# A change to a kernel

A Trainium2 kernel in raw Bass. Each change is traced through the code before it is run; then its result is given, and at the end why.

## The inputs

From the reference program:

~~~python
D_MODEL = 2048
BATCH = 1
SEQ = 256
DEPTH = 2
DEC_BATCH = 8
DEC_SEQ = 1
PAST_LEN = 256
PAGE_SIZE = 128
HS = 64
D_A = D_MODEL // 2
H_A = D_A // HS
R_W = 64
R_A = 64
R_V = 32
GN_EPS = 64e-5
HD = 64
D_B = D_MODEL // 2
H_B = D_B // HD
G_KV = 4
R_Q = H_B // G_KV
KV_W = G_KV * HD
CMP_LEN = 32
CMP_STRIDE = 16
CMP_HID = 128
SEL_LEN = 64
N_TOP = 16
WIN = 512
Q_BLOCK = 32
NUM_BUCKETS = 32
MAX_DIST = 128
SCALE = HD ** -0.5
A_COLS = 4 * D_A + R_W + R_A
B_COLS = 2 * D_B + 6 * KV_W + 3 * H_B
IN_COLS = A_COLS + B_COLS + 2 * D_MODEL
ALPHA = (2 * DEPTH) ** 0.25
BETA = (8 * DEPTH) ** -0.25
LN_EPS = 1e-5
NEG = -1e30
kernel_name = 'hybrid_rwkv7_nsa_decoder_step'
~~~

The reference program's inputs, by name, type and shape:

~~~text
x_prompt: float32 [1, 256, 2048]
x_sample: float32 [8, 1, 2048]
cache_kv: float32 [2, 20, 128, 4, 4, 64]
cache_win_kv: float32 [2, 8, 256, 2, 4, 64]
state_wkv: float32 [2, 8, 16, 64, 64]
state_shift: float32 [2, 8, 4224]
page_table: int32 [8, 2]
w_in: float32 [2, 2048, 11952]
mu_shift: float32 [2, 4224]
rw_w0: float32 [2, 1024]
rw_w2: float32 [2, 64, 1024]
rw_a0: float32 [2, 1024]
rw_a2: float32 [2, 64, 1024]
rw_kk: float32 [2, 1024]
rw_ka: float32 [2, 1024]
rw_rk: float32 [2, 16, 64]
rw_gn_g: float32 [2, 1024]
rw_gn_b: float32 [2, 1024]
rw_v0: float32 [1, 1024]
rw_v1: float32 [1, 1024, 32]
rw_v2: float32 [1, 32, 1024]
cmp_w1: float32 [2, 2, 2048, 128]
cmp_b1: float32 [2, 2, 128]
cmp_w2: float32 [2, 2, 128, 64]
cmp_b2: float32 [2, 2, 64]
rel_bias: float32 [32, 16]
w_up_a: float32 [2, 1024, 2048]
w_up_b: float32 [2, 1024, 2048]
w_out: float32 [2, 2048, 2048]
ln_g: float32 [2, 2048]
ln_b: float32 [2, 2048]
~~~

## The kernel

This version passes the check below. Parts that the changes do not touch are left out, as marked.

~~~python
import math
from contextlib import ExitStack
import numpy as np
import concourse.bass as bass
from concourse import mybir
F32 = mybir.dt.float32
I32 = mybir.dt.int32
ALU = mybir.AluOpType
ACT = mybir.ActivationFunctionType
AX = mybir.AxisListType
P = 128
D = 2048
KT = D // P
SEQ, NB = 256, 8
T = SEQ + NB
DEPTH = 2
HD = 64
NG, NH = 4, 16
# ... lines 19 to 22 left out
C = 64
NCH = SEQ // C
NPAIR = 8
NQUAD = NPAIR // 2
LEVELS = 5
NBLK = 15
NSQ = NB + 1
CMP_N = 2 * NSQ * 16
# ... lines 31 to 34 left out
TAIL_COL = GL_COL + 48
# ... lines 36 to 51 left out
STRICT, INCL, LV0, EYE, LV0T = 0, 1, 2, 8, 9
# ... lines 53 to 60 left out
N_TILES = len(TILES)
# ... lines 62 to 84 left out
for level in range(1, LEVELS + 1):
# ... lines 86 to 97 left out
def plan():
    upto = {}
    for L in range(DEPTH):
        first = L * N_TILES * KT
# ... lines 102 to 116 left out
def constants():
# ... lines 118 to 120 left out
    lv = []
# ... lines 122 to 125 left out
    rows = np.stack([p >= 31, p >= 0], 1)
# ... lines 127 to 134 left out
        for it, names in enumerate(rounds):
# ... lines 136 to 144 left out
def hybrid_trunk(nc, ins, outs):
# ... lines 146 to 148 left out
    with ExitStack() as ctx:
# ... lines 150 to 153 left out
        XT = sb("XT", [P, KT, T])
        H = sb("H", [P, H_TILES, T])
# ... lines 156 to 164 left out
        VF = sb("VF", [P, 8, T])
        VT = sb("VT", [P, 3, 4 * P])
# ... lines 167 to 192 left out
        PB = ctx.enter_context(nc.psum_tensor("PB", [P, 8, 512], F32))
        def cm(i, n=1):
            return CM[:, i * P:(i + n) * P]
        def small(i, n=1):
            return CM[:, SMALL_C + i * C:SMALL_C + (i + n) * C]
# ... lines 198 to 211 left out
        AR = take(P, 2 * NCH, 2 * C).rearrange("p q (x n) -> p q x n", x=2)
        BT, KTT, VS, GP = take(P, 2, SEQ), take(P, 2, SEQ), take(P, 2, T), take(P, 2 * NCH, C + 1)
        ST = take(P, 4, C).rearrange("p (i w) n -> p i w n", w=2)
# ... lines 215 to 223 left out
        G4 = take(P, 4 * NCH, 2, C)
        at_xx = used[0]
        XX, YY, LM = take(P, 4 * NCH, C), take(P, 2 * NCH, C), take(P, 2 * NCH, C)
        TOK = take(P, 6, NCH * C).rearrange("p (i w) (c n) -> p i w c n", w=2, n=C)
        LT = take(P, 2 * NCH, C)
        RS, US, STD = take(P, 2, C), take(P, 2, C), take(P, 2, C)
# ... lines 230 to 266 left out
        flat = lambda a: a[:, :, :].rearrange("p t n -> p (t n)")
# ... lines 268 to 280 left out
        OS1, OS3, OS2, OS4 = (block_of(flat(TOEP), i * BLK * P) for i in range(4))
        FA, FB = flat(VT)[:, 0:2 * T], flat(VT)[:, 2 * T:4 * T]
        FM = [FA, FB]
        FU = [flat(VT)[:, 4 * T + h * HALF:4 * T + (h + 1) * HALF] for h in range(2)]
# ... lines 285 to 300 left out
        S = {}
# ... lines 302 to 304 left out
        lv = range(1, LEVELS + 1)
        ch = range(NCH)
        steps("idle", 1, v="zero")
        steps("par", 1, v="om half ka eps")
        steps("low", DEPTH, v=" ".join(f"kk{i}" for i in range(8)) + " max rs kn kn2", a=lambda L: " ".join(f"sq{i}" for i in range(8)) + " lo" + (" vv" if L else "") + " sqrt", t=lambda L: ("vv " if L else "") + "ss bc bc2")
        steps("rw", DEPTH * NQUAD,
# ... lines 311 to 317 stand in the diff
        steps("rs", DEPTH, t="vec y", v="vec " + " ".join(f"m1{h} sa{h} w{h} m2{h} s1{h} m3{h} s2{h} m4{h} y{h}" for h in range(2)) + " y2 out")
        steps("gn", DEPTH, t="mu mu2 var bc bc2", v="yc yc2 eps rs yn yn2 aff bon sz out", a="sq sq2 tanh sqrt")
        steps("cm", DEPTH * 2, a="ctx th", t="h out", v="x0 x x2 x3 x4 g out")
        steps("cb", DEPTH, t="sc pt", v="zero add max sub sum rc cg ok ps", a="exp pt")
        steps("sc", DEPTH * UNITS, t="s0 s1 s", v="add max", a="exp")
        steps("pv", DEPTH * UNITS, t="pt0 pt1 o", v="rc cg ps", a="pt0 pt1")
        steps("po", DEPTH * UNITS, v="o")
        steps("as", DEPTH, t="sc0 sc1 pt n o tr", a="exp pt os", v="zero q gm gsr add max rc cg ps back")
# ... lines 326 to 328 left out
        steps("mm", DEPTH * MAINS, v=lambda it: "mixa mixb" if it % MAINS < KV_PAIR else "")
# ... lines 330 to 339 left out
        steps("ln", DEPTH, t="head hvar mu var", v=" ".join(f"sum{i}" for i in range(1, HEAD)) + " hm hc0 sum12 sum13 hc1 hc2 ycb0 ycb1 d e yca0 yca1 rs yn0 yn1 yn2 yca2 yn3 yn4 "
              + " ".join(f"aff{i}" for i in range(SPLIT, KT)), a="hq0 hq1 hq2 hv sq0 sq1 sqrt " + " ".join(f"aff{i}" for i in range(SPLIT)))
        parts = [(0, 1), (1, 4), (4, 8), (8, 12), (12, 16)]
        stores = [(0, 3), (3, 6), (6, 9), (9, 12), (12, 16)]
        def step(key, it, name):
            return S[key].sem, S[key].value[it, name]
# ... lines 346 to 350 left out
        def mark(key, it, ins, name):
            S[key].done(ins, it, name)
# ... lines 353 to 360 left out
        def projected(eng, L, kind, i=0):
# ... lines 362 to 519 left out
        def _(po):
# ... lines 521 to 553 left out
            for L in range(DEPTH):
# ... lines 555 to 558 left out
                nc.gpsimd.memset(flat(VT)[:, :], 0.0)
                mark("yl_p", L, nc.gpsimd.memset(YL[3][:, :, :], 0.0), "zero")
                dma(TOEP[:, :, :], toep, d_toep)
                for hq in range(NQUAD):
                    po.wait_ge(*step("rw_v", L * NQUAD + hq, f"s{NCH - 1}"))
                    for w in range(2):
                        dma(win_old[L, 2 * hq + w], c_win[L, 2 * hq + w], st_win)
                        dma(wkv_prompt[L, 2 * hq + w], ST[:, NCH % 2, w, :], st_wkv)
                all_projected(po, L, "q", 7)
                po.wait_ge(*step("mm_v", L * MAINS + KV_PAIR - 1, "mixb"))
                dma(shift_t[L], SHO[:, :, :], st_shift)
                dma(kv_t[L], H[:, KV0:KV0 + 12, :], st_kv)
                if L + 1 < DEPTH:
                    po.wait_ge(*step("rw_t", (L + 1) * NQUAD - 1, "low"))
                    dma(WA2[:, :], lora[L + 1], d_lora)
                before(po, "rw_t", (L + 1) * NQUAD)
                po.wait_ge(*step("rw_a", (L + 1) * NQUAD - 1, f"o{NCH - 1}"))
                po.wait_ge(st_wkv, (L + 1) * NPAIR * 16)
                halves = [slice(h * C // 2, (h + 1) * C // 2) for h in range(2)]
                for h, i in enumerate(halves):
                    dma(S4[:, i, :], states[L, :, i, :], d_state[h])
                def load_pages(kd):
                    for b in range(NB):
                        for pg in range(2):
# ... lines 583 to 587 left out
                for h, i in enumerate(halves):
# ... lines 589 to 623 left out
                for g in range(1, BOTH):
# ... lines 625 to 629 left out
                    if GATES <= g < OUTS:
                        wa, wb = UWA[g % 2], UWB[g % 2]
                        half = lambda a, k: a[:, :, k * QK * P:(k + 1) * QK * P]
                        two = lambda a: a.rearrange("p (h k) n -> p h (k n)", h=2)
# ... lines 634 to 647 left out
        def _(pe):
# ... lines 649 to 652 left out
            def project(*place):
                while at[0] < UPTO[place]:
# ... lines 655 to 664 left out
                    rows, bank, start, stop = slice(0, P), 6 + s, k == 0, k == KT - 1
                    x = XT[:, k, :]
                    if kind == "gl":
                        rows, start, stop = slice(k % 2 * C, k % 2 * C + C), k < 2, k >= KT - 2
# ... lines 669 to 695 left out
            def main_pair(L, m):
# ... lines 697 to 699 left out
                first, second = PB[:, 2 + m % 2 * 2, :], PB[:, 3 + m % 2 * 2, :]
# ... lines 701 to 734 left out
            def gate_pair(L, g):
# ... lines 736 to 738 left out
                first, second = PB[:, 2 + g % 2 * 2, :], PB[:, 3 + g % 2 * 2, :]
# ... lines 740 to 773 left out
            def up_pair(L, i):
# ... lines 775 to 778 left out
                first, second = ([PB[:, 4 * h + 2 * (g % 2) + i, :] for h in range(2)] for i in range(2))
# ... lines 780 to 815 left out
            def out_pair(L, j, begin, end):
# ... lines 817 to 820 left out
                first, second = PB[:, 4 + j % 2 * 2, :], PB[:, 5 + j % 2 * 2, :]
# ... lines 822 to 825 left out
                for unit in order[begin:end]:
# ... lines 827 to 839 left out
                    elif product == 1:
                        if k == 0:
                            pair_loaded(pe, L, g, 1)
                        ins = mm(b, w[1][:, k, :], H[:, BLK + k, t0], start=False, stop=k == BLK - 1, skip_group_check=True)
# ... lines 844 to 848 left out
                    elif product == 3:
                        ins = mm(d, OS1[:, k, :], OT[:, 0, k, :], start=False, stop=k == BLK - 1, skip_group_check=True)
                    elif product == 4:
# ... lines 852 to 855 left out
                        ins = mm(a, OS2[:, k, :], OT[:, 1, k, :], start=False, stop=k == BLK - 1, skip_group_check=True)
                    elif product == 5:
# ... lines 858 to 860 left out
                        ins = mm(c, w[3][:, k, :], OT[:, 3, k, :], start=False, stop=k == BLK - 1, skip_group_check=True)
                    else:
                        if k == 0:
                            pe.wait_ge(*step("os_v", sums, "s4"))
                        ins = mm(d, OS4[:, k, :], H[:, BLK + k, t1], start=False, stop=k == BLK - 1, skip_group_check=True)
                    if k == BLK - 1 and product in (1, 3, 4, 5, 6):
# ... lines 867 to 880 stand in the diff
                    main_pair(L, m)
                    if m == NORM_PAIR:
                        if L == 0:
# ... lines 884 to 889 left out
                        for k in range(8):
                            pe.wait_ge(*step("low_a", L, f"sq{k}"))
                            rows, sel = to_row(k)
                            ins = mm(PB[rows, 0, 0:T], sel, SQ[:, k, :], start=k < 4, stop=k >= 4)
# ... lines 894 to 896 left out
                for k in range(6):
                    rows, sel = from_row(k)
                    ins = mm(PB[:, k, 0:T], sel, RN[rows, :], start=True, stop=True)
# ... lines 900 to 902 left out
                for k in range(6, 8):
                    rows, sel = from_row(k)
                    ins = mm(PB[:, k - 6, 0:T], sel, RN[rows, :], start=True, stop=True)
                mark("low_t", L, ins, "bc2")
                for hq in range(NQUAD):
                    it = L * NQUAD + hq
                    def wait(*pairs):
                        for key, name in pairs:
                            pe.wait_ge(*step(key, it, name))
                    if hq == 0:
                        pe.wait_ge(d_lora, 16 * (L + 1))
                        pe.wait_ge(*step("low_v", L, "kn2"))
# ... lines 915 to 921 stand in the diff
                        ins = mm(PB[:, 2 + w, 0:T], WA2[C:P, cols], TLO[C:P, :], start=True, stop=True)
                        if L:
                            ins = mm(PB[:, 4 + w, 0:T], V2W[:, cols], VV1[:, :], start=True, stop=True)
                    mark("rw_t", it, ins, "low")
                    project(L, hq, "low")
                    wait(("rw_v", "rk"), ("rw_a", "th"))
                    for w in range(2):
                        ins = mm(PB[:, w, 0:T], cm(BLOCK), RK[:, w, :], start=True, stop=True)
                    mark("rw_t", it, ins, "bon")
                    project(L, hq, "bon")
                    wait(("rw_v", "kt"),)
# ... lines 933 to 974 stand in the diff
                            else:
                                ins = mm(PB[low(ra), 0, q * C:q * C + 32], LM[up(oa), q, 32:C], XX[up(oa), q, 0:32], start=True, stop=True)
                            if j < LEVELS:
                                ins = beside(j, q, ra)
                        mark("rw_t", it, ins, f"y{j}")
                        project(L, hq, f"y{j}")
                        wait(("rw_a", f"y{j}"),)
                        for q in range(2 * NCH):
                            cols = slice(q * 32, q * 32 + 32)
                            if j < LEVELS:
                                for ra in both:
                                    mm(packed_half(PB[other(ra), 4, cols], j), XX[ra, 2 * NCH + q, :], left(YL[j - 1][ra, q, :], j), start=True, stop=True)
                            for ra in both:
                                if j < LEVELS:
                                    ins = mm(packed_half(PB[ra, 5, cols], j), YL[j - 1][ra, q, :], right(XX[ra, 2 * NCH + q, :], j), start=True, stop=True)
                                else:
                                    ins = mm(PB[up(ra), 5, q * C + 32:q * C + C], YY[low(ra), q, 0:32], XX[low(ra), 2 * NCH + q, 32:C],
                                             start=True, stop=True)
                        mark("rw_t", it, ins, f"z{j}")
                        project(L, hq, f"z{j}")
                    wait(("rw_v", "st"))
                    for c in ch:
                        pairs = [(w, slice((w * NCH + c) * C, (w * NCH + c + 1) * C)) for w in range(2)]
                        if c:
# ... lines 999 to 1009 stand in the diff
                        project(L, hq, f"u{c}")
# ... lines 1011 to 1021 stand in the diff
                        mark("rw_t", it, ins, f"o{c}")
# ... lines 1023 to 1029 stand in the diff
                for n, t in enumerate((6, 7, 10, 11)):
                    projected(pe, L, "kv", t)
                    if n:
                        pe.wait_ge(*step("mixv_a", L, f"v{n - 1}"))
# ... lines 1034 to 1062 left out
                for k in range(8):
                    if k == 6:
                        pe.wait_ge(*step("gn_a", L, "sq2"))
                    rows, sel = to_row(k)
# ... lines 1067 to 1070 left out
                for k in range(6):
                    rows, sel = from_row(k)
# ... lines 1073 to 1076 left out
                for k in range(6, 8):
                    rows, sel = from_row(k)
# ... lines 1079 to 1113 left out
                for u in range(UNITS):
                    for t in range(2):
                        for e in range(2):
                            col = (u * 2 + t) * 16
# ... lines 1118 to 1120 left out
                def scores(u):
# ... lines 1122 to 1124 left out
                    first, second = slice(0, P), slice(P, SEQ)
# ... lines 1126 to 1145 left out
                for u in range(UNITS):
# ... lines 1147 to 1170 left out
                    col = (u % 2) * 256
# ... lines 1172 to 1179 left out
                    rows = slice(32 * r, 32 * r + NBLK)
# ... lines 1181 to 1214 left out
                for odd in range(2):
# ... lines 1216 to 1222 left out
                    for m in range(NB // 2):
                        b = 2 * m + odd
                        rows = slice(32 * m, 32 * m + NBLK)
# ... lines 1226 to 1251 left out
                for k in range(HEAD):
                    pe.wait_ge(*step("ln_a", L, f"hq{k // 4}"))
                    rows = slice(32 * (k % 4), 32 * (k % 4) + 32)
# ... lines 1255 to 1273 left out
        def _(sc):
            act = nc.scalar.activation
            at = [0]
            def copy(out, in_):
                return act(out, in_, ACT.Copy)
# ... lines 1279 to 1281 left out
            def take_out(*place):
                while (at[0] + 1) * KT <= UPTO[place]:
# ... lines 1284 to 1296 left out
                    elif kind == "gl":
                        copy(H[:, t, :], psum).then_inc(tile_out[s], 1)
# ... lines 1299 to 1305 left out
            for L in range(DEPTH):
# ... lines 1307 to 1309 left out
                for m in range(MAINS):
                    it = L * MAINS + m
                    first, second, f = PB[:, 2 + m % 2 * 2, :], PB[:, 3 + m % 2 * 2, :], FM[m % 2]
# ... lines 1313 to 1341 left out
                for hq in range(NQUAD):
                    it = L * NQUAD + hq
                    hp = 2 * hq
                    def wait(*pairs):
                        for key, name in pairs:
                            sc.wait_ge(*step(key, it, name))
                    before(sc, "rw_v", it)
                    before(sc, "rw_t", it)
                    if hq == 0:
                        sc.wait_ge(*step("low_v", L, "kn2"))
                    wait(("rw_t", "low"))
                    for i, col in enumerate((W0H, A0H, V0H)[:2 + L]):
                        for w in range(2):
                            bias = PD[:, L, col + hp + w:col + hp + w + 1]
                            ins = act(TH[:, i, w, :], PB[:, 2 * i + w, 0:T], ACT.Tanh, bias=bias, scale=0.5)
                    mark("rw_a", it, ins, "th")
                    wait(("rw_v", "cum"), ("rw_v", "one"))
                    cs = CS.rearrange("p w (c n) -> p (w c) n", n=C)
                    act(GP[:, :, 1:C + 1], cs, ACT.Exp)
                    act(GI[:, :, :], CS[:, :, :], ACT.Exp, scale=-1.0)
                    vec = lambda i: SV[:, i, hp * 8:hp * 8 + 16].rearrange("p (w b) -> p w b", b=NB)
                    mark("rw_a", it, act(vec(1), LW[:, :, SEQ:T], ACT.Exp), "exp")
                    wait(("rw_v", "kp"))
                    vs = VS if L else VF[:, hp:hp + 2, :]
                    copy(vec(0), H[:, hp:hp + 2, SEQ:T])
                    copy(vec(2), KP[:, :, SEQ:T])
                    copy(vec(4), KN[:, hp:hp + 2, SEQ:T])
                    copy(vec(5), BB[:, :, SEQ:T])
                    take_out(L, hq, "low")
                    if L:
                        wait(("rw_v", "vm"))
                    mark("rw_a", it, copy(vec(3), vs[:, :, SEQ:T]), "sv")
# ... lines 1374 to 1384 stand in the diff
                        if j < LEVELS:
                            sc.wait_ge(*step("yl_p", L, "zero"))
                            y = left(YL[j - 1].rearrange("p q n -> p (q n)"), j)
                            mark("rw_a", it, copy(y, packed_half(PB[:, 0, 0:256], j)), f"y{j}")
# ... lines 1389 to 1406 stand in the diff
                before(sc, "rw_t", (L + 1) * NQUAD)
                before(sc, "rw_v", (L + 1) * NQUAD)
                mark("mix_a", L, copy(SG[:, :], H[C:C + 48, GL, :]), "half")
                sc.wait_ge(*step("mix_v", L, "gl"))
                mark("mix_a", L, act(SG[:, :], SG[:, :], ACT.Tanh, scale=0.5), "tanh")
                def stage_rows(kd):
                    for g in range(NG):
                        tile = H[(g % 2) * HD:(g % 2) * HD + HD, KV0 + 2 * kd + g // 2, 0:SEQ].rearrange(
                            "p (a i j two) -> p two a j i", two=2, j=8, i=8)
                        for par in range(2):
                            ins = copy(CTX[par * HD:par * HD + HD, 2 * NB:2 * NSQ, :, 8 * g:8 * g + 8], tile[:, par])
# ... lines 1418 to 1420 left out
                for n in range(4):
                    sc.wait_ge(*step("mix_t", L, f"v{n}"))
                    copy(VT[:, 0:2, n * P:n * P + P], PB[:, 2, 0:SEQ].rearrange("p (t n) -> p t n", n=P))
                    ins = copy(VT[0:NB, 2, n * P:n * P + P], PB[0:NB, 2, SEQ:SEQ + P])
# ... lines 1425 to 1429 left out
                mark("mix_a", L, copy(GT.rearrange("p a b -> p (a b)"), PB[:, 4, 0:96]), "gates")
                sc.wait_ge(*step("mix_t", L, "pick"))
                mark("mix_a", L, copy(GS.rearrange("p a b -> p (a b)"), PB[:, 5, 0:24]), "pick")
# ... lines 1433 to 1503 left out
                for odd in range(2):
# ... lines 1505 to 1508 left out
                    for m in range(NB // 2):
                        rows = slice(32 * m, 32 * m + NBLK)
# ... lines 1511 to 1518 left out
                for g in range(GATES):
                    it = L * GATES + g
                    first, second, f = PB[:, 2 + g % 2 * 2, :], PB[:, 3 + g % 2 * 2, :], FM[g % 2]
# ... lines 1522 to 1530 left out
                for g in range(UPS):
# ... lines 1532 to 1536 left out
                    first, second = ([PB[:, 4 * h + 2 * (g % 2) + i, 0:HALF] for h in range(2)] for i in range(2))
# ... lines 1538 to 1570 left out
        def _(ve):
            tt, ts, stt = nc.vector.tensor_tensor, nc.vector.tensor_scalar, nc.vector.scalar_tensor_tensor
            cp, red, recip = nc.vector.tensor_copy, nc.vector.tensor_reduce, nc.vector.reciprocal
            at, mixed = [0], [0]
            def spread(a, *shape):
                return a.broadcast_to(list(shape))
            def mix(*place):
                while (at[0] + 1) * KT <= UPTO[place]:
# ... lines 1579 to 1588 left out
                    ve.wait_ge(scaled, mixed[0])
                    cp(SHO[:, t, :], PB[:, 6 + s, SEQ - 1:T])
                    stt(dest[:, 1:SEQ], PB[:, 6 + s, 0:SEQ - 1], mu, dest[:, 1:SEQ], ALU.mult, ALU.add)
                    stt(dest[:, SEQ:T], SHT[:, L, t, :], mu, dest[:, SEQ:T], ALU.mult, ALU.add).then_inc(tile_out[s], 1)
# ... lines 1593 to 1625 left out
            def main_pairs(L):
                for m in range(MAINS):
                    it = L * MAINS + m
                    first, second, f = PB[:, 2 + m % 2 * 2, :], PB[:, 3 + m % 2 * 2, :], FM[m % 2]
                    ve.wait_ge(*step("mp_a", it, "c"))
                    mark("mp_v", it, tt(f[:, 0:HALF], f[:, 0:HALF], first[:, HALF:T], ALU.add), "f11")
# ... lines 1632 to 1649 left out
                    mark("mp_v", it, tt(f[:, T + HALF:2 * T], f[:, T + HALF:2 * T], FU[m % 2], ALU.add), "y")
                    ve.wait_ge(*step("mp_t", it, "st4"))
                    mark("mp_v", it, tt(f[:, HALF:HALF + T].rearrange("p (a n) -> p a n", n=HALF),
                                        second[:, 0:T].rearrange("p (a n) -> p a n", n=HALF),
# ... lines 1654 to 1660 stand in the diff
            mark("par_v", 0, ts(PD[:, :, V0H:V0H + 8], PT[:, :, PV0:PV0 + 8], 0.5, None, ALU.mult), "half")
            mark("par_v", 0, ts(PD[:, :, KA1:KA1 + 8], PT[:, :, PKA:PKA + 8], -1.0, 1.0, ALU.mult, ALU.add), "ka")
            mark("par_v", 0, nc.vector.memset(PD[:, :, EPS:EPS + 1], 4 * LN_EPS), "eps")
            for L in range(DEPTH):
# ... lines 1665 to 1684 left out
                for hq in range(NQUAD):
                    it = L * NQUAD + hq
                    hp = 2 * hq
                    def wait(*names):
                        for n in names:
                            key, name = n if isinstance(n, tuple) else ("rw_v", n)
                            ve.wait_ge(*step(key, it, name))
                    def v(name, ins):
                        mark("rw_v", it, ins, name)
# ... lines 1694 to 1698 left out
                    vs = VS if L else VF[:, pair, :]
                    projected(ve, L, "r", hp + 1)
                    wait(("rw_a", "th"))
# ... lines 1702 to 1722 left out
                    wait(("rw_a", "exp"))
# ... lines 1724 to 1727 left out
                    for w in range(2):
                        q = slice(w * NCH, w * NCH + NCH)
                        ins = tt(AR[:, q, 1, :], q4(rr[:, w, 0:SEQ]), GP[:, q, 1:C + 1], ALU.mult)
                    v("rt", ins)
                    v("bt", tt(BT[:, :, :], BB[:, :, 0:SEQ], GI[:, :, :], ALU.mult))
                    v("kt", tt(KTT[:, :, :], KP[:, :, 0:SEQ], GI[:, :, :], ALU.mult))
                    if L:
                        v("vd", tt(TMP[:, :, :], VF[:, pair, :], H[:, hp + V0:hp + V0 + 2, :], ALU.subtract))
# ... lines 1736 to 1738 left out
                        v("vm", tt(VS[:, :, :], H[:, hp + V0:hp + V0 + 2, :], TMP[:, :, :], ALU.add))
                        wait("vm")
                    mix(L, hq, "low")
                    wait(("rw_t", "bon"))
                    v("bon", tt(H[:, hp + K0:hp + K0 + 2, :], PB[:, 0:2, 0:T], vs, ALU.mult))
                    mix(L, hq, "bon")
                    wait(("rw_t", "a1"), ("rw_a", "sv"), "kt")
                    for w in range(2):
                        masked = [(slice(0, P), slice(0, P), 0), (slice(0, C), slice(C, P), 1), (slice(C, P), slice(0, C), 1)]
                        for rows, psum_rows, i in masked:
                            ins = tt(G4[rows, (2 * w + i) * NCH:(2 * w + i) * NCH + NCH].rearrange("p q x n -> p q (x n)"),
                                     PB[psum_rows, 2 + 2 * w + i, :].rearrange("p (c n) -> p c n", n=P),
                                     spread(small(STRICT, 2)[psum_rows].unsqueeze(1), rows.stop - rows.start, NCH, P), ALU.mult)
                        v(f"g4{w}", ins)
                    wait("g41")
                    xt = XX[:, 2 * NCH:4 * NCH, :]
                    lt = G4.rearrange("p (w i c) x n -> p w i c x n", w=2, i=2)[:, :, 0, :, 0, :]
                    by_pair = lambda a: a.rearrange("p (w c) n -> p w c n", w=2)
                    level = lambda m: spread(small(m).unsqueeze(1).unsqueeze(1), P, 2, NCH, C)
# ... lines 1758 to 1764 stand in the diff
                    v("lm1", tt(LM[:, :, :], LT[:, :, :], eight(LV0 + 1), ALU.mult))
                    for name in ("a1", "tok"):
                        mix(L, hq, name)
                    for j in range(1, LEVELS + 1):
                        wait(("rw_t", f"y{j}"))
                        if j < LEVELS:
                            v(f"lm{j + 1}", tt(LM[:, :, :], LT[:, :, :], eight(LV0 + j + 1), ALU.mult))
                        mix(L, hq, f"y{j}")
                        wait(("rw_t", f"z{j}"))
# ... lines 1774 to 1778 left out
                        if j < LEVELS:
                            m, n = 2 ** j, 2 * NCH * C
                            xs = ARENA[:, at_xx:at_xx + 2 * (n + m)].rearrange("p (a n) -> p a n", a=2)[:, :, 0:n]
                            xs = xs.rearrange("p a (b two m) -> p a b two m", two=2, m=m)[:, :, :, 0, :]
                            v(f"z{j}", tt(xs, xs, PB[:, 4:6, 0:256].rearrange("p a (b m) -> p a b m", m=m), ALU.add))
                        else:
                            for a in range(2):
                                up = slice(a * C, a * C + 32)
# ... lines 1787 to 1792 left out
                    v("st", nc.vector.memset(ST[:, 0, :, :], 0.0))
                    decay = GP[:, :, C:C + 1].rearrange("p (w c) o -> p w c o", w=2)
                    for c in ch:
                        mix(L, hq, f"r{c}")
                        mix(L, hq, f"u{c}")
                        wait(f"s{c - 1}" if c else "st")
# ... lines 1799 to 1807 stand in the diff
                mark("mix_v", L, tt(SG[:, :], SG[:, :], H[0:48, GL, :], ALU.add), "gl")
                own("mix_a", "tanh")
                mark("mix_v", L, ts(SG[:, :], SG[:, :], 0.5, 0.5, ALU.mult, ALU.add), "gate")
                own("rs_t", "vec")
                for a in range(2):
                    cp(VEC[a * C:a * C + C, 0:4, :], PB[0:C, 0, :].rearrange("p (q n) -> p q n", n=P)[:, :, a * C:a * C + C])
                    ins = cp(VEC[a * C:a * C + C, 4:6, :], PB[0:C, 1, 0:2 * P].rearrange("p (q n) -> p q n", n=P)[:, :, a * C:a * C + C])
                mark("rs_v", L, ins, "vec")
                own("rs_v", "vec")
                for h in range(2):
                    i = slice(h * C // 2, (h + 1) * C // 2)
# ... lines 1819 to 1869 left out
                for kd in range(2):
                    ik = L * 2 + kd
                    def wait2(*pairs):
# ... lines 1873 to 1876 left out
                    first, last = (PB[:, 3 * h:3 * h + 2, 0:CMP_N].rearrange("p a (m n) -> p a m n", n=16) for h in range(2))
# ... lines 1878 to 1886 left out
                    wait2(("cm_a", "th"))
# ... lines 1888 to 1904 left out
                for t in range(2):
                    n = 7 + 8 * t
                    for e in range(2):
                        src = PB[:, 3 + e, 0:256].rearrange("p (g r t n) -> p t g r n", g=2, t=2, n=16)[:, t, :, :, 0:n]
# ... lines 1909 to 1957 left out
                for u in range(UNITS):
# ... lines 1959 to 1962 left out
                    ve.wait_ge(*step("sc_a", it, "exp"))
# ... lines 1964 to 2008 left out
                for g in range(NG):
                    rows = slice((g % 2) * HD, (g % 2) * HD + HD)
# ... lines 2011 to 2078 left out
                for g in range(GATES):
                    it = L * GATES + g
                    first, second, f = PB[:, 2 + g % 2 * 2, :], PB[:, 3 + g % 2 * 2, :], FM[g % 2]
# ... lines 2082 to 2096 left out
                for g in range(UPS):
                    it = L * UPS + g
                    first, second = ([PB[:, 4 * h + 2 * (g % 2) + i, :] for h in range(2)] for i in range(2))
# ... lines 2100 to 2139 left out
                for j in range(PAIRS):
                    it = L * PAIRS + j
                    first, second = PB[:, 4 + j % 2 * 2, :], PB[:, 5 + j % 2 * 2, :]
                    both = XT[:, 2 * j:2 * j + 2, :].rearrange("p t n -> p (t n)")
# ... lines 2144 to 2208 left out
def packed(i):
# ... lines 2210 to 2220 left out
    for n, (kind, t) in enumerate(TILES + MAIN + PAIRED):
# ... lines 2222 to 2226 left out
        else:
            col, m = t * P, P
            if kind == "gl":
                m = 48
            if kind == "ga":
                col = TAIL_COL + 8 * P + t * P
            if kind == "gb":
                col = TAIL_COL + 24 * P + t * P
            source = w_in
            if kind in ("q", "zb"):
                source, col = (w_q, (t - Q0) * P) if kind == "q" else (w_zb, (t - ZB0) * P)
# ... lines 2238 to 2282 left out
def unpacked(r):
# ... lines 2284 to 2286 left out
    rows = kv_t.transpose(0, 3, 2, 1).reshape(DEPTH, T, 6, NG, HD)
# ... lines 2288 to 2304 left out
    arrays, ins, outs = {}, [], []
# ... lines 2306 to 2313 left out
~~~

## The check

Each version is built for the chip and then run in the instruction-level simulator with its race detector on. The run must end, and the outputs must be finite and agree with the reference within bounds. A version can fail by a data race, a semaphore race, a deadlock, NaN or inf, wrong values, a read of memory that it has not written, or a refusal by the build. The simulator fills memory that was never written with NaN and refuses most reads of bytes that still belong to an earlier tile.

## Change 1, to the kernel above

~~~diff
--- before.py
+++ after.py
@@ -311,7 +311,7 @@
               t="low bon a1 tok " + " ".join(f"y{j} z{j}" for j in lv) + " " + " ".join(f"r{c} u{c} s{c} o{c}" for c in ch),
               a="th exp sv lt tok " + " ".join(f"y{j}" + (" tokb" if j == 1 else "") for j in lv) + " " + " ".join(f"r{c} u{c} o{c}" for c in ch),
               v=lambda it: ("lw one gate cum kb kf kp rk at rt bt kt " + ("vd vg vm " if it >= NQUAD else "") + "bon g40 g41 x0 x1 x2 lm1 "
-                            + " ".join(f"lm{j + 1} z{j}" for j in range(1, LEVELS)) + f" z{LEVELS} st " + " ".join(f"d{c} s{c}" for c in ch)))
+                            + " ".join(f"lm{j + 1} z{j}" for j in range(1, LEVELS)) + f" z{LEVELS} st " + " ".join(f"d{c} s{c} o{c}" for c in ch)))
         steps("yl", DEPTH, p="zero")
         steps("mix", DEPTH, a="half tanh gates pick", t="v0 v1 v2 v3 gates pick", v="gl gate")
         steps("mixv", DEPTH, a="v0 v1 v2 v3")
@@ -867,14 +867,18 @@
                         mark("op_t", it, ins, {1: "st1", 3: "st2", 4: "st3", 5: "st4p", 6: "st4"}[product])
             both = [slice(a * C, a * C + C) for a in range(2)]
             other = lambda ra: both[1 - ra.start // C]
+            home = lambda w, ra: other(ra) if w else ra
             up, low = (lambda ra: slice(ra.start, ra.start + 32)), (lambda ra: slice(ra.start + 32, ra.stop))
             each = [(c, ra) for c in range(NCH) for ra in both]
             eight = [(q, ra) for q in range(2 * NCH) for ra in both]
+            mixed = [(q, ra) for q in (0, 1, 4, 2, 5, 3, 6, 7) for ra in both]
             def keep_busy(x, bank, n):
                 for _ in range(n):
                     mm(PB[:, bank, 0:T], x[:, 0:P], x, start=True, stop=True)
             pe.wait_ge(*step("idle_v", 0, "zero"))
-            keep_busy(flat(VT)[:, 0:T], 1, 4)
+            for bank in range(2):
+                mm(PB[:, bank, :], flat(VT)[:, 0:P], flat(VT)[:, 0:512], start=True, stop=True)
+            keep_busy(flat(VT)[:, 0:T], 1, 1)
             for L in range(DEPTH):
                 two_tiles(L)
                 for m in range(MAINS):
@@ -915,7 +919,7 @@
                         pe.wait_ge(*step("low_a", L, "lo"))
                     else:
                         pe.wait_ge(*step("rw_a", it - 1, f"o{NCH - 1}"))
-                        pe.wait_ge(*step("rw_v", it - 1, f"s{NCH - 1}"))
+                        pe.wait_ge(*step("rw_v", it - 1, f"o{NCH - 1}"))
                     for w in range(2):
                         cols = slice((2 * hq + w) * P, (2 * hq + w) * P + P)
                         mm(PB[:, w, 0:T], WA2[0:C, cols], TLO[0:C, :], start=True, stop=True)
@@ -933,42 +937,48 @@
                     for w in range(2):
                         for c, ra in each:
                             for i, src in enumerate((BT, KTT)):
-                                to = other(ra) if i else ra
+                                to = other(home(w, ra)) if i else home(w, ra)
                                 ins = mm(PB[to, 2 + 2 * w + i, c * P:c * P + P], src[ra, w, c * C:c * C + C],
                                          AR[ra, w * NCH + c].rearrange("p x n -> p (x n)"), start=True, stop=True)
                     mark("rw_t", it, ins, "a1")
                     project(L, hq, "a1")
                     wait(("rw_v", "bon"), ("rw_v", "g40"))
                     vs = VS if L else VF[:, 2 * hq:2 * hq + 2, :]
-                    for i, src in ((0, vs), (2, KTT)):
+                    for i, src in enumerate((vs, KTT)):
+                        if i:
+                            wait(("rw_v", "g41"))
                         for w in range(2):
                             for c, ra in each:
-                                q = w * NCH + c
                                 at_c = slice(c * C, c * C + C)
-                                col = slice(q * C, q * C + C)
-                                b, a = BT[ra, w, at_c], AR[ra, q, 0, :]
+                                lo, hi = (slice((h * NCH + c) * C, (h * NCH + c + 1) * C) for h in range(2))
+                                b, a = BT[ra, w, at_c], AR[ra, w * NCH + c, 0, :]
+                                to = home(w, ra)
                                 if i:
-                                    mm(PB[other(ra), 1, col], a, b, start=True, stop=True)
+                                    mm(PB[other(to), w, lo], a, b, start=True, stop=True)
                                 else:
-                                    mm(PB[other(ra), 3, col], b, a, start=True, stop=True)
-                                ins = mm(PB[ra, i, col], src[ra, w, at_c], small(EYE)[ra], start=True, stop=True)
+                                    mm(PB[other(to), 2 + w, lo], b, a, start=True, stop=True)
+                                rows = PB[to, 4 + w, lo] if i else PB[to, 3 - w, hi]
+                                ins = mm(rows, src[ra, w, at_c], small(EYE)[ra], start=True, stop=True)
                     mark("rw_t", it, ins, "tok")
                     project(L, hq, "tok")
                     def beside(j, q, ra):
                         w, c = divmod(q, NCH)
                         k = (2 * w + 1) * NCH + c
+                        hm = home(w, ra)
                         if j == 1:
-                            return mm(PB[ra, 3, q * C:q * C + C], BT[ra, w, c * C:c * C + C], small(EYE)[ra], start=True, stop=True)
-                        weights = {2: G4[ra, k, 0, :], 3: TOK[ra, 0, w, c, :], 4: TOK[ra, 2, w, c, :]}[j]
-                        x = G4[ra, k, 1, :] if j == 3 else TOK[ra, 0, w, c, :]
-                        return mm(PB[ra, j - 1, q * C:q * C + C], weights, x, start=q == 0, stop=True, skip_group_check=True)
+                            return mm(PB[hm, 1 + w, q * C:q * C + C], BT[ra, w, c * C:c * C + C], small(EYE)[ra], start=True, stop=True)
+                        weights = {2: G4[hm, k, 0, :], 3: TOK[hm, 0, 1 - w, c, :], 4: TOK[hm, 2, w, c, :]}[j]
+                        x = G4[hm, k, 1, :] if j == 3 else TOK[hm, 0, 1 - w, c, :]
+                        to, bank = {2: (hm, 1 + 2 * w), 3: (hm, 2), 4: (ra, 3 - 2 * w)}[j]
+                        first = {2: c == 0, 3: q == 0, 4: False}[j]
+                        return mm(PB[to, bank, q * C:q * C + C], weights, x, start=first, stop=True, skip_group_check=True)
                     for j in lv:
                         wait(("rw_v", f"lm{j}" if j == 1 else f"z{j - 1}"))
                         if j == 1:
                             wait(("rw_a", "tok"))
-                        if j == 4:
+                        if j == 2:
                             wait(("rw_a", "tokb"))
-                        for q, ra in eight:
+                        for q, ra in mixed if j in (1, 4) else eight:
                             oa = other(ra)
                             if j < LEVELS:
                                 ins = mm(packed_half(PB[ra, 0, q * 32:q * 32 + 32], j), LM[oa, q, :], left(XX[oa, q, :], j), start=True, stop=True)
@@ -999,11 +1009,18 @@
                             wait(("rw_v", f"s{c - 1}"))
                         for w, cq in pairs:
                             for ra in both:
-                                ins = mm(PB[ra, 1, cq], AR[ra, w * NCH + c, 0, :], ST[ra, c % 2, w, :], start=False, stop=True, skip_group_check=True)
+                                ins = mm(PB[home(w, ra), 1 + 2 * w, cq], AR[ra, w * NCH + c, 0, :], ST[ra, c % 2, w, :], start=False, stop=True,
+                                         skip_group_check=True)
                         mark("rw_t", it, ins, f"r{c}")
                         project(L, hq, f"r{c}")
                         wait(("rw_a", f"r{c}"))
+                        if c:
+                            wait(("rw_v", f"o{c - 1}"))
                         for w in range(2):
+                            if w:
+                                for ra in both:
+                                    mm(PB[home(1, ra), 2, pairs[1][1]], ST[ra, c % 2, 1, :], AR[ra, NCH + c, 1, :], start=False, stop=True,
+                                       skip_group_check=True)
                             for ra in both:
                                 ins = mm(PB[ra, 0, w * C:w * C + C], XX[ra, (2 + w) * NCH + c, :], RS[ra, w, :], start=True, stop=True)
                         mark("rw_t", it, ins, f"u{c}")
@@ -1011,11 +1028,11 @@
                         wait(("rw_a", f"u{c}"))
                         for w, cq in pairs:
                             for ra in both:
-                                ins = mm(PB[ra, 3, cq], TOK[ra, 1, w, c, :], US[ra, w, :], start=False, stop=True, skip_group_check=True)
+                                hm = home(w, ra)
+                                ins = mm(PB[ra, 3 - 2 * w, cq], TOK[hm, 1, w, c, :], US[hm, w, :], start=False, stop=True, skip_group_check=True)
                         mark("rw_t", it, ins, f"s{c}")
-                        for w, cq in pairs:
-                            for ra in both:
-                                mm(PB[ra, 2, cq], ST[ra, c % 2, w, :], AR[ra, w * NCH + c, 1, :], start=False, stop=True, skip_group_check=True)
+                        for ra in both:
+                            mm(PB[ra, 2, pairs[0][1]], ST[ra, c % 2, 0, :], AR[ra, c, 1, :], start=False, stop=True, skip_group_check=True)
                         for w, cq in pairs:
                             for ra in both:
                                 ins = mm(PB[ra, 2, cq], US[ra, w, :], G4[ra, 2 * w * NCH + c, 1, :], start=False, stop=True, skip_group_check=True)
@@ -1023,7 +1040,7 @@
                         project(L, hq, f"s{c}")
                 project(L, "mixers")
                 pe.wait_ge(*step("rw_a", (L + 1) * NQUAD - 1, f"o{NCH - 1}"))
-                pe.wait_ge(*step("rw_v", (L + 1) * NQUAD - 1, f"s{NCH - 1}"))
+                pe.wait_ge(*step("rw_v", (L + 1) * NQUAD - 1, f"o{NCH - 1}"))
                 for q in range(6):
                     ins = transpose(PB[0:C, q // 4, (q % 4) * P:(q % 4) * P + P], SV[:, q, :])
                 mark("rs_t", L, ins, "vec")
@@ -1374,11 +1391,12 @@
                     take_out(L, hq, "bon")
                     take_out(L, hq, "a1")
                     rows = TOK.rearrange("p i w c n -> p i (w c n)")
-                    of_chunk = lambda bank, c: PB[:, bank, :].rearrange("p (w c n) -> p w c n", w=2, n=C)[:, :, c, :]
+                    two = lambda a: a.rearrange("p (w n) -> p w n", w=2)
+                    banks = PB[:, :, :].rearrange("p b n -> p (b n)")
                     wait(("rw_t", "tok"))
-                    mark("rw_a", it, copy(LT.rearrange("p q n -> p (q n)"), PB[:, 3, :]), "lt")
-                    copy(rows[:, 0], PB[:, 0, :])
-                    mark("rw_a", it, copy(rows[:, 2], PB[:, 2, :]), "tok")
+                    mark("rw_a", it, copy(two(LT.rearrange("p q n -> p (q n)")), PB[:, 2:4, 0:256]), "lt")
+                    copy(two(rows[:, 0]), PB[:, 2:4, 256:512])
+                    mark("rw_a", it, copy(two(rows[:, 2]), PB[:, 4:6, 0:256]), "tok")
                     take_out(L, hq, "tok")
                     for j in lv:
                         wait(("rw_t", f"y{j}"))
@@ -1389,18 +1407,20 @@
                         else:
                             mark("rw_a", it, copy(YY[:, :, 0:32], PB[:, 0, :].rearrange("p (q n) -> p q n", n=C)[:, :, 0:32]), f"y{j}")
                         if j == 1:
-                            mark("rw_a", it, copy(rows[:, 1], PB[:, 3, :]), "tokb")
+                            source = banks[:, 512:512 + 2 * 768].rearrange("p (w n) -> p w n", w=2)[:, :, 0:256]
+                            mark("rw_a", it, copy(two(rows[:, 1]), source), "tokb")
                         take_out(L, hq, f"y{j}")
                         take_out(L, hq, f"z{j}")
                     for c in ch:
                         wait(("rw_t", f"r{c}"))
-                        mark("rw_a", it, copy(RS[:, :, :], of_chunk(1, c)), f"r{c}")
+                        source = banks[:, 512 + c * C:512 + c * C + 2 * 1280].rearrange("p (w n) -> p w n", w=2)[:, :, 0:C]
+                        mark("rw_a", it, copy(RS[:, :, :], source), f"r{c}")
                         take_out(L, hq, f"r{c}")
                         wait(("rw_t", f"u{c}"))
                         mark("rw_a", it, copy(US.rearrange("p w n -> p (w n)"), PB[:, 0, 0:P]), f"u{c}")
                         take_out(L, hq, f"u{c}")
                         wait(("rw_t", f"o{c}"))
-                        mark("rw_a", it, copy(H[:, hp:hp + 2, c * C:c * C + C], of_chunk(2, c)), f"o{c}")
+                        mark("rw_a", it, copy(H[:, hp, c * C:c * C + C], PB[:, 2, c * C:c * C + C]), f"o{c}")
                         take_out(L, hq, f"s{c}")
                 take_out(L, "mixers")
                 projected(sc, L, "gl")
@@ -1654,7 +1674,7 @@
                                         spread(FU[m % 2].unsqueeze(1), P, 2, HALF), ALU.add), "fin")
                     if m + 1 < MAINS:
                         main_sums(L, m + 1)
-            mark("idle_v", 0, nc.vector.memset(flat(VT)[:, 0:T], 0.0), "zero")
+            mark("idle_v", 0, nc.vector.memset(flat(VT)[:, 0:512], 0.0), "zero")
             ve.wait_ge(d_par, 32)
             mark("par_v", 0, ts(PD[:, :, OM:OM + A_TILES], PT[:, :, MU:MU + A_TILES], -1.0, 1.0, ALU.mult, ALU.add), "om")
             ts(PD[:, :, W0H:W0H + 16], PT[:, :, PW0:PW0 + 16], 0.5, None, ALU.mult)
@@ -1758,7 +1778,7 @@
                     v("x0", tt(by_pair(xt), lt, level(LV0), ALU.mult))
                     eight = lambda m: spread(small(m).unsqueeze(1), P, 2 * NCH, C)
                     wait(("rw_t", "tok"))
-                    v("x1", tt(XX[:, 0:2 * NCH, :], PB[:, 1, :].rearrange("p (q n) -> p q n", n=C), eight(LV0T), ALU.mult))
+                    v("x1", tt(by_pair(XX[:, 0:2 * NCH, :]), PB[:, 0:2, 0:256].rearrange("p w (c n) -> p w c n", n=C), level(LV0T), ALU.mult))
                     wait("x1")
                     v("x2", tt(XX[:, :, :], XX[:, :, :], spread(small(EYE).unsqueeze(1), P, 4 * NCH, C), ALU.add))
                     wait(("rw_a", "lt"))
@@ -1799,9 +1819,13 @@
                         v(f"d{c}", tt(STD[:, :, :], ST[:, c % 2], spread(decay[:, :, c], P, 2, C), ALU.mult))
                         wait(("rw_t", f"s{c}"), f"d{c}")
                         for w in range(2):
-                            ins = stt(ST[:, (c + 1) % 2, w, :], PB[:, 3, (w * NCH + c) * C:(w * NCH + c + 1) * C], GP[:, w * NCH + c, C:C + 1], STD[:, w, :],
-                                      ALU.mult, ALU.add)
+                            ins = stt(ST[:, (c + 1) % 2, w, :], PB[:, 3 - 2 * w, (w * NCH + c) * C:(w * NCH + c + 1) * C], GP[:, w * NCH + c, C:C + 1],
+                                      STD[:, w, :], ALU.mult, ALU.add)
                         v(f"s{c}", ins)
+                        wait(("rw_t", f"o{c}"))
+                        for a in range(2):
+                            ins = cp(H[a * C:a * C + C, hp + 1, c * C:c * C + C], PB[C - a * C:P - a * C, 2, (NCH + c) * C:(NCH + c + 1) * C])
+                        v(f"o{c}", ins)
                         mix(L, hq, f"s{c}")
                 mix(L, "mixers")
                 own("mix_a", "half")
~~~

### Trace

1. The hunks, in order.
- `steps("rw")`: VectorE gains the step `o{c}`.
- Helpers `home` and `mixed`; warm-up matmuls fill banks 0 and 1, 512 columns, from `VT[:, 0:512]`.
- TensorE quad start waits on `rw_v o3` instead of `s3`.
- `a1`: w=1 outputs go to swapped halves.
- `tok`: outputs move to banks 2+w and 3-w (i=0), w and 4+w (i=1), with a new wait on `g41`.
- `beside`: new banks and start flags; the `tokb` wait moves to j=2; order `mixed` for j=1 and 4.
- `r{c}`: bank 1+2w. The `u{c}` phase gains a wait on `rw_v o{c-1}` and a write to bank 2.
- `s{c}`: bank 3-2w; the ST product keeps only w=0.
- The TensorE tail waits on `rw_v o3`.
- ScalarE: new sources for `lt`, `tok`, `tokb`, `r{c}`; `o{c}` copies only w=0.
- VectorE: wider memset; `x1` reads banks 0:2; `s{c}` reads bank 3-2w; new copy `o{c}` from bank 2.

2. Warm-up. `memset(flat(VT)[:, 0:512])` is marked `zero`, and TensorE waits on it before reading. VT holds 1536 columns, and N=512 fills one bank. Does a later read need these writes? At j=5 the `YY` copy reads `PB[:, 0]` at q*64..q*64+32 up to column 480 on all partitions, while the matmul writes only `low(ra)`. The old `tok` filled bank 0; the new one writes columns 0:256 only. The warm-up covers the rest, so these bytes are written.

3. `a1` and `tok`, readers against writers. i=0 writes banks 2 and 3, read by `g40`, which is waited on. i=1 writes banks 0 and 1 (read by `bon`, waited) and banks 4 and 5 (read by `g41`, newly waited). Afterwards ScalarE reads `PB[:, 2:4]` and `PB[:, 4:6, 0:256]`, and VectorE `x1` reads `PB[:, 0:2, 0:256]`: disjoint banks. Row tiles for i=0: bank 2 receives rows ra into `other(ra)` for both w, and bank 3 receives rows ra into ra for both w. Each bank and quadrant has one row tile.

4. Layout. With `to = home(w, ra)`, G4 i=0 lands at home, and i=1 lands at `other(home)`, which the `masked` swap returns to home. LT slot w comes from bank 2+w, columns 0:256. `PB[to, 3 - w, hi]` is copied by `two(rows[:, 0])` from banks 2, 3, so w lands in slot 1-w, matching `TOK[hm, 0, 1 - w, c, :]`. `rows[:, 2]` takes bank 4+w into slot w, matching `TOK[hm, 2, w, c, :]`. The indices agree.

5. `beside`, j=1. q=0 writes bank 1, columns 0:64; q=4 writes bank 2, columns 256:320; q=7 bank 2, columns 448:512. The `tokb` source starts at 512 (bank 1, column 0) and at 512+768=1280 (bank 2, column 256): correct. The writes wait on `lm1`, issued after VectorE's `wait("x1")`, and on `rw_a tok`. `mixed` names each of 0..7 once.

6. Written-bits. The Trainium skill, "PSUM — Partial Sum Buffer", states that a starting matmul clears the bits of the whole bank on the quadrants it writes, and that a non-starting one overwrites where the bit is clear. j=2 starts at q=0 (bank 1, both halves) and q=4 (bank 3, both halves), after waiting on `tokb`. It sets bits on bank 1, columns 0:256, and bank 3, columns 256:512. j=3 starts bank 2 at q=0 and overwrites the rest. j=4 never starts: w=0 writes bank 3, columns 0:256, and w=1 bank 1, columns 256:512. No printed line writes those after the j=2 clear, so they overwrite. `r{c}` then adds onto the j=2 values and `s{c}` onto the j=4 values, as intended.

7. Chunk loop, banks 1 and 3. The `r{c}` source: c=0 gives 512 (bank 1, column 0) and 1792 (bank 3, column 256); c=3 gives 704 and 1984; the slice ends at 3264, under 4096. TensorE `r{c}` waits on `rw_v s{c-1}`, the VectorE read of banks 3 and 1. TensorE `s{c}` follows the wait on `rw_a r{c}`. VectorE `s{c}` waits on `rw_t s{c}`, after which TensorE writes only bank 2 and projection banks until `r{c+1}`. These two banks are ordered.

8. Bank 2, writes. The new matmul `PB[home(1, ra), 2, pairs[1][1]]` takes rows ra into `other(ra)`; the later ones take rows ra into ra. The wait on `rw_a u{c}` lies between them, and `u{c}` is marked on a later matmul. Against the readers of chunk c-1: VectorE is covered by `wait(("rw_v", f"o{c - 1}"))`, and ScalarE by `rw_a r{c}`, which follows its `o{c-1}` in a FIFO queue. For w=1, `US[ra, 1]` and G4 are in home layout, so the three contributions meet at home; the VectorE copy swaps the halves back.

9. Bank 2, reads. ScalarE: `wait(("rw_t", f"o{c}"))`, then `copy(H[:, hp, ...], PB[:, 2, c * C:c * C + C])`, 128 partitions. VectorE: `wait(("rw_t", f"o{c}"))`, then `cp(..., PB[C - a * C:P - a * C, 2, (NCH + c) * C:...])`. For c=0, ScalarE reads columns 0:64 on all four quadrants, and VectorE reads columns 256:320 on partitions 64:128, then 0:64. For c=3 the columns are 192:256 and 448:512. Does anything order the two? VectorE's prior waits are `rw_t s{c}` and its own `d{c}`, which place it behind ScalarE's `u{c}` only. ScalarE's prior wait is `rw_t u{c}`, which places it behind VectorE's `o{c-1}` only. Both are released by the same increment. The Trainium skill, "PSUM — Partial Sum Buffer", states that a ScalarE read with a VectorE read on one bank and quadrant collides, even at disjoint columns. Before the change ScalarE alone read bank 2 here. This is an unordered bank conflict, first at L=0, hq=0, c=0.

10. Remaining places. Waits: VectorE reaches `o{c-1}` needing only `rw_t o{c-1}`, marked before TensorE's new wait, so no cycle forms. The next quad and the tail wait on `rw_v o3`, covering the last bank 2 read and the write of `H[hp + 1]`. The new copy is fp32, has one PSUM input, and starts at partition 0 or 64 through dim 0. ST parity: VectorE rewrites `ST[c % 2]` at `s{c+1}`, after `rw_t s{c+1}`, later than both TensorE reads. GpSimd still waits on `rw_a o3` only, before loading S4; the placement of S4 is left out.

11. Weighing. Steps 2 to 8 close on layout, written-bits and write-read order. Step 9 leaves two engines on bank 2 with no semaphore between them, on every chunk. The remaining doubt is whether the detector counts two reads as a conflict. The forecast is a data race: a PSUM bank conflict between the two `o0` copies in the first quad.

Verdict before the run: it fails with a data race (chance of passing: 33 in 100).

### Result

The version failed with a data race.

~~~text
PsumBankConflict: PSUM bank conflict (core 0): Activation READ(PB) and the earlier DVE READ(PB) both use PSUM bank 2, partitions 0-31, and nothing orders them: the earlier instruction is DVE instruction #285 and engine Activation is only synchronized with DVE instructions through #280.
Prior Instruction I-18847 : DVE TensorCopy out=[dt.float32@H_set+1047816:[[16368, 64], [1, 64]]] in=[dt.float32@PB_set+1280:[[4096, 64], [1, 64]]]  update:S[rw_v]++1
Current Instruction I-16674 : ACT Activation wait:S[rw_t]>=18 out=[dt.float32@H_set:[[16368, 128], [1, 64]]] in=[dt.float32@PB_set+1024:[[4096, 128], [1, 64]], 0, 1, 0] func=ActivationFunctionType.Copy  update:S[rw_a]++1
~~~

## Why change 1 failed

Another version passed the same check. Against the failing version (the hunks that bear on the fault; 5 others are left out):

~~~diff
--- before.py
+++ after.py
@@ -309,7 +309,7 @@
         steps("low", DEPTH, v=" ".join(f"kk{i}" for i in range(8)) + " max rs kn kn2", a=lambda L: " ".join(f"sq{i}" for i in range(8)) + " lo" + (" vv" if L else "") + " sqrt", t=lambda L: ("vv " if L else "") + "ss bc bc2")
         steps("rw", DEPTH * NQUAD,
               t="low bon a1 tok " + " ".join(f"y{j} z{j}" for j in lv) + " " + " ".join(f"r{c} u{c} s{c} o{c}" for c in ch),
-              a="th exp sv lt tok " + " ".join(f"y{j}" + (" tokb" if j == 1 else "") for j in lv) + " " + " ".join(f"r{c} u{c} o{c}" for c in ch),
+              a="th exp sv lt tok " + " ".join(f"y{j}" + (" tokb" if j == 1 else "") for j in lv) + " " + " ".join(f"r{c} u{c}" for c in ch),
               v=lambda it: ("lw one gate cum kb kf kp rk at rt bt kt " + ("vd vg vm " if it >= NQUAD else "") + "bon g40 g41 x0 x1 x2 lm1 "
                             + " ".join(f"lm{j + 1} z{j}" for j in range(1, LEVELS)) + f" z{LEVELS} st " + " ".join(f"d{c} s{c} o{c}" for c in ch)))
         steps("yl", DEPTH, p="zero")
@@ -1029,17 +1028,16 @@
                         for w, cq in pairs:
                             for ra in both:
                                 hm = home(w, ra)
-                                ins = mm(PB[ra, 3 - 2 * w, cq], TOK[hm, 1, w, c, :], US[hm, w, :], start=False, stop=True, skip_group_check=True)
+                                ins = mm(PB[ra, 2 - w, cq], TOK[hm, 1, w, c, :], US[hm, w, :], start=False, stop=True, skip_group_check=True)
                         mark("rw_t", it, ins, f"s{c}")
                         for ra in both:
-                            mm(PB[ra, 2, pairs[0][1]], ST[ra, c % 2, 0, :], AR[ra, c, 1, :], start=False, stop=True, skip_group_check=True)
+                            mm(PB[ra, 3, pairs[0][1]], ST[ra, c % 2, 0, :], AR[ra, c, 1, :], start=False, stop=True, skip_group_check=True)
                         for w, cq in pairs:
                             for ra in both:
-                                ins = mm(PB[ra, 2, cq], US[ra, w, :], G4[ra, 2 * w * NCH + c, 1, :], start=False, stop=True, skip_group_check=True)
+                                ins = mm(PB[ra, 3, cq], US[ra, w, :], G4[ra, 2 * w * NCH + c, 1, :], start=False, stop=True, skip_group_check=True)
                         mark("rw_t", it, ins, f"o{c}")
                         project(L, hq, f"s{c}")
                 project(L, "mixers")
-                pe.wait_ge(*step("rw_a", (L + 1) * NQUAD - 1, f"o{NCH - 1}"))
                 pe.wait_ge(*step("rw_v", (L + 1) * NQUAD - 1, f"o{NCH - 1}"))
                 for q in range(6):
                     ins = transpose(PB[0:C, q // 4, (q % 4) * P:(q % 4) * P + P], SV[:, q, :])
@@ -1413,14 +1411,12 @@
                         take_out(L, hq, f"z{j}")
                     for c in ch:
                         wait(("rw_t", f"r{c}"))
-                        source = banks[:, 512 + c * C:512 + c * C + 2 * 1280].rearrange("p (w n) -> p w n", w=2)[:, :, 0:C]
+                        source = banks[:, 512 + c * C:512 + c * C + 2 * 768].rearrange("p (w n) -> p w n", w=2)[:, :, 0:C]
                         mark("rw_a", it, copy(RS[:, :, :], source), f"r{c}")
                         take_out(L, hq, f"r{c}")
                         wait(("rw_t", f"u{c}"))
                         mark("rw_a", it, copy(US.rearrange("p w n -> p (w n)"), PB[:, 0, 0:P]), f"u{c}")
                         take_out(L, hq, f"u{c}")
-                        wait(("rw_t", f"o{c}"))
-                        mark("rw_a", it, copy(H[:, hp, c * C:c * C + C], PB[:, 2, c * C:c * C + C]), f"o{c}")
                         take_out(L, hq, f"s{c}")
                 take_out(L, "mixers")
                 projected(sc, L, "gl")
@@ -1819,12 +1815,13 @@
                         v(f"d{c}", tt(STD[:, :, :], ST[:, c % 2], spread(decay[:, :, c], P, 2, C), ALU.mult))
                         wait(("rw_t", f"s{c}"), f"d{c}")
                         for w in range(2):
-                            ins = stt(ST[:, (c + 1) % 2, w, :], PB[:, 3 - 2 * w, (w * NCH + c) * C:(w * NCH + c + 1) * C], GP[:, w * NCH + c, C:C + 1],
+                            ins = stt(ST[:, (c + 1) % 2, w, :], PB[:, 2 - w, (w * NCH + c) * C:(w * NCH + c + 1) * C], GP[:, w * NCH + c, C:C + 1],
                                       STD[:, w, :], ALU.mult, ALU.add)
                         v(f"s{c}", ins)
                         wait(("rw_t", f"o{c}"))
+                        cp(H[:, hp, c * C:c * C + C], PB[:, 3, c * C:c * C + C])
                         for a in range(2):
-                            ins = cp(H[a * C:a * C + C, hp + 1, c * C:c * C + C], PB[C - a * C:P - a * C, 2, (NCH + c) * C:(NCH + c + 1) * C])
+                            ins = cp(H[a * C:a * C + C, hp + 1, c * C:c * C + C], PB[C - a * C:P - a * C, 3, (NCH + c) * C:(NCH + c + 1) * C])
                         v(f"o{c}", ins)
                         mix(L, hq, f"s{c}")
                 mix(L, "mixers")
~~~

The new VectorE copy `cp(H[a * C:a * C + C, hp + 1, ...], PB[C - a * C:P - a * C, 2, ...])` and ScalarE's `copy(H[:, hp, ...], PB[:, 2, c * C:c * C + C])` both wait on `rw_t o{c}`, and neither waits for the other.

The message names this pair. `rw_t>=18` is `o0` of the first quad: 4 steps, 10 for `y`/`z`, then `r0 u0 s0 o0`. Offset 1024 is bank 2, column 0, and offset 1280 is bank 2, column 256. The H offset 1047816 = 64 × 16368 + 264 is partition 64, tile 1, so the VectorE copy is a=1, reading partitions 0:64.

The rule comes from the Trainium skill, "PSUM — Partial Sum Buffer": two engines on one bank and quadrant collide, read against read and disjoint columns included. The message agrees. In the original kernel ScalarE was the sole reader of bank 2 at this step.

The passing version removes ScalarE's `o{c}` copy and step and gives VectorE `cp(H[:, hp, ...], PB[:, 3, ...])`. One engine now reads the output bank, which is a cure. The move to bank 3 alone would likely not cure it (not run).

A chip would be harmed: by that page overlapping reads raise status 1004 and mostly return wrong data.

The trace in hindsight. Step 9 decided it, with the right pair, bank, columns and trip (L=0, hq=0, c=0). One phrase is false: step 10, "GpSimd still waits on `rw_a o3` only". Before the S4 load it also runs `before(po, "rw_t", ...)` and waits on `st_wkv`; what it lacks is a wait on `rw_v o3`. The message settles the doubt of step 11: two reads count as a conflict, as the page cited in step 9 already stated. Steps 6, 7 and 9 rested on partly left-out bodies of `project`, `take_out` and `mix`. The S4 question of step 10 rested on a left-out placement and is not settled by this failure. No second fault was named.

To carry over. When the evacuation of one PSUM bank is split between ScalarE and VectorE, check that one read waits for the other or that they use different banks or quadrants. A shared wait on the TensorE producer and disjoint columns do not separate them.
